# A change to a kernel

A Trainium2 kernel in raw Bass. Each change is traced through the code before it is run; then its result is given, and at the end why.

## The inputs

From the reference program:

~~~python
D_MODEL = 1024
BATCH = 1
SEQ = 512
DEPTH = 2
PLE_DIM = 256
MLA_HEADS = 8
MLA_NOPE = 64
MLA_ROPE = 32
MLA_V = 64
MLA_QK = MLA_NOPE + MLA_ROPE
MLA_Q_LORA = 384
MLA_KV_LORA = 128
ROPE_THETA = 10000.0
Q_BLOCK = 128
FNET_GROUPS = 4
GQA_Q_HEADS = 8
GQA_KV_HEADS = 2
GQA_GROUP = GQA_Q_HEADS // GQA_KV_HEADS
GQA_HEAD_DIM = 64
WINDOW = 128
WIN_BLOCK = 128
FFN_DIM = -(-8 * D_MODEL // (3 * 256)) * 256
RMS_EPS = 1e-6
IN_SPLITS = (MLA_Q_LORA, MLA_KV_LORA, MLA_ROPE,
             GQA_Q_HEADS * GQA_HEAD_DIM, GQA_KV_HEADS * GQA_HEAD_DIM, GQA_KV_HEADS * GQA_HEAD_DIM,
             D_MODEL, D_MODEL, D_MODEL)
IN_COLS = sum(IN_SPLITS)
HEAD_DIM = 64
A_HEADS = 8
B_HEADS = 4
DILATED_CONFIGS = ((128, 1), (512, 4), (2048, 16))
MAX_WINDOW = 2048
A_WIDTH = A_HEADS * HEAD_DIM
B_QK_WIDTH = B_HEADS * 2 * HEAD_DIM
B_V_WIDTH = B_HEADS * 2 * HEAD_DIM
ATTN_IN = 3 * A_WIDTH + 2 * B_QK_WIDTH + B_V_WIDTH
ATTN_OUT = A_WIDTH + B_V_WIDTH
LRU_WIDTH = D_MODEL
def setup_inputs(seed=0):
    out = dict(first_inputs(seed))
    for name, value in second_inputs(seed + 1).items():
        if name != "x":
            out[name + "_2"] = value
    return out
def setup_inputs(seed=0):
    import zlib
    import numpy as np
    out = dict(_drawn_inputs(seed))
    spreads = {}
    factors = {'mla_q_norm': 4.023,
     'gqa_sink': 5.316,
     'attn_norm_2': 6.695,
     'a_q_norm_2': 8.0,
     'a_k_norm_2': 8.0,
     'b_q_norm_2': 8.0,
     'b_k_norm_2': 8.0,
     'b_sub_norm_2': 8.0,
     'b_lam_q1_2': 7.848,
     'b_lam_k1_2': 8.0,
     'rec_norm_2': 8.0,
     'rec_conv_b_2': 5.307,
     'rec_gate_a_b_2': 58.297,
     'rec_gate_x_b_2': 56.971,
     'ffn_norm_2': 5.825,
     'ffn_conv_b_2': 8.0}
    for name, (base, spread) in spreads.items():
        noise = np.random.default_rng([zlib.crc32(name.encode()), seed]).standard_normal(out[name].shape)
        drawn = base * np.exp(spread * noise) if base else spread * noise
        out[name] = __import__('jax').numpy.asarray(drawn.astype(out[name].dtype))
    for name, factor in factors.items():
        out[name] = (out[name] * factor).astype(out[name].dtype)
    return out
~~~

## The kernel

This version passes the check below. Parts that the changes do not touch are left out, as marked.

~~~python
from contextlib import ExitStack
import numpy as np
import concourse.bass as bass
from concourse import mybir
P = 128
SEQ = 512
ST = SEQ // P
DM = 1024
DT = DM // P
LAYERS = 2
FFN1 = 2816
FT1 = FFN1 // P
FFN2 = 3 * DM
FT2 = FFN2 // P
MLA_H, MLA_QK, MLA_NOPE, MLA_ROPE, MLA_V = 8, 96, 64, 32, 64
# ... lines 16 to 27 left out
FGROUP = 256
# ... lines 29 to 43 left out
SLOTS = 4
BLOCKS = 8
AHEAD = 3
BANKS = 4
LAG = 3
# ... lines 49 to 56 left out
    at, n = {}, 0
# ... lines 58 to 67 left out
    for name, tiles in names:
        at[name] = n
# ... lines 70 to 72 left out
def unit_list():
# ... lines 74 to 77 left out
    def gates_and_branch(name, l, rows, gate, tiles=range(DT)):
# ... lines 79 to 104 left out
    def conv_ffn(l):
# ... lines 106 to 130 left out
class Stage:
    def __init__(self, kind, reps, units, tiles, per, *, u0, t0, base, rb=None, width=0, where=None, src=None, dst=None,
                 gain=None, n=0, stat=False, y=None, gy=None, t=0, made=None, kt=0, first=False, last=False, op=0, mode=None,
                 heads=0, comps=1, out=None, l=0, proj=None, rope=None, qk=None, att=None, norm=None, taps=0, ahead=None, put_off=False):
        self.kind, self.reps, self.units, self.tiles, self.per = kind, reps, units, tiles, per
        self.u0, self.t0, self.base = u0, t0, base
        self.rb, self.width, self.where = rb, width, where
        self.src, self.dst, self.gain, self.n, self.stat = src, dst, gain, n, stat
        self.y, self.gy, self.t, self.made, self.kt = y, gy, t, made, kt
# ... lines 140 to 146 stand in the diff
        return self.u0 + r * self.units + j
    def bank(self, k):
        if self.kind in HOSTS:
            k %= BANKS - 1
        return (self.t0 + k) % BANKS
    def use(self, k, r=0):
        if self.kind in HOSTS:
            n = BANKS - 1
            return (self.t0 + k % n) // BANKS + k // n
        return (self.t0 + k) // BANKS + r * (self.tiles // BANKS)
# ... lines 157 to 161 left out
def plan():
    steps, count = [], {}
    at = [0, 0]
    def add(kind, reps=1, units=0, tiles=0, per=(), **opt):
        st = Stage(kind, reps, units, tiles, dict(per), u0=at[0], t0=at[1], base=dict(count), **opt)
        at[0] += reps * units
        at[1] += reps * tiles
        for k, v in st.per.items():
            count[k] = count.get(k, 0) + reps * v
        steps.append(st)
        return st
    def norm(rb, width, where="now", ahead=None):
        per = {k: 1 for k in ("norm_summed", "mean_square_ready", "factors_ready")}
# ... lines 175 to 178 left out
        return add("norm", per=per, rb=rb, width=width, where=where, ahead=None if ahead is None else early(ahead))
    def early(k):
        EARLY.add(at[0] + k)
        return at[0] + k
    def operand(src, dst, gain, n, stat, y=None, gy=None, t=0, made=None, ahead=None):
        per = {"operand_hi_ready": n, "operand_ready": n}
# ... lines 185 to 195 stand in the diff
            per |= {"operand_hi_ready": 2, "operand_ready": 2}
        return add("branch", reps, 4, 4, per, kt=kt, src=src, first=first, last=last, op=op, norm=norms, t=t)
    def out_y(src, kt, y, op=None):
        n, op = -(-kt // BLOCKS), need(kt) if op is None else op
        add("zero", per={"sum_cleared": 1})
        return add("out_y", 2, 4 * n, 4, {"square_added": 4}, kt=kt, src=src, y=y, op=op, put_off=True)
    def residual(src, kt, gain):
        n, op = -(-kt // BLOCKS), need(kt)
        per = {}
# ... lines 205 to 211 left out
        per = {k: n for k in ("scores_ready", "exp_ready", "probs_ready", "probs_turned", "turned_copied")}
# ... lines 213 to 219 left out
    tables = add("tables1", per={"table_stepped": 16, "table_looked_up": 9})
    start = add("init", tiles=DT, per={"rows_turned": DT, "dft_hi_ready": 1, "dft_lo_ready": 1})
    for l in range(LAYERS):
        if l == 0:
# ... lines 224 to 233 stand in the diff
        attention("gqa", GQA_H // 2, "OC", l=l, proj=pr, made=fb)
        fb.tables = tables
        need_oc = need(GQA_H // 2)
        fb.cq = cq
        operand("CQ", "CQ", f"mla_q_norm{l}", QT, False, made=pr)
# ... lines 239 to 241 left out
        fb.proj.begun = True
        rp = add("rope", tiles=1, per={"rope_rotated": 1, "cos_applied": 1, "rope_added": 1, "rope_keys_doubled": 1, "rope_keys_spread": 1}, proj=pr)
        heads = add("mla_heads", units=5, tiles=20, per={"part_multiplied": 4 + 11, "rope_scaled": 1}, op=need_cq, made=cq)
        bm = add("branch_mla", units=2 * (DT - 2), tiles=16, per={"gate_ready": DT - 2, "product_ready": DT - 2}, kt=GQA_H // 2, src="OC", op=need_oc, t=2)
        attention("mla", MLA_H // 2, "OA", l=l, rope=rp, made=bm)
        bm.att.qk = heads
        branch(MLA_H // 2, "OA", False, True)
# ... lines 249 to 260 stand in the diff
        add("ple_in", tiles=2, per={"ple_turned": 2, "operand_hi_ready": 2, "operand_ready": 2}, made=load)
        out_y("F1", FT1, "YH", op)
        first = add("ple_first", units=1, tiles=4, per={"ple_projected": 3}, op=need(2), put_off=True)
# ... lines 264 to 275 stand in the diff
    diff = attention("banded", DIL_H // 2 + DIFF_H, "O2", l=0, qk=qk)
    sub = add("sub_norm", att=diff, per={"out_square_ready": 4, "out_squares_summed": 1, "out_mean_ready": 1, "out_factors_ready": 1, "out_factors_spread": 4, "out_scaled": 4, "operand_hi_ready": 4, "operand_ready": 4}, ahead=early(3))
    sub.res = residual("O2", DT, "ffn_norm_20")
    sub.res.halves = True
    def conv_ffn(l, gain):
# ... lines 281 to 290 left out
        per={"conv_begun": DT, "conv_tap_added": 3 * DT, "part_multiplied": 14, "gate_ready": DT, "decay_ready": DT, "tanh_ready": DT, "decay_squared": DT, "decay_rest_ready": DT, "root_ready": DT,
             "gated_input_ready": DT, "scan_input_ready": DT, "scan_done": DT, "product_ready": DT, "operand_hi_ready": 2 * DT, "operand_ready": 2 * DT},
# ... lines 293 to 298 left out
def build(nc, wall, wnyq, xin, pin, posi, posc, cols, consts, gmask, dft, dftc, dil, lamv, out_):
    with ExitStack() as ctx:
# ... lines 301 to 312 left out
        X = place("X", [P, DT, SEQ])
        h_at = base[0]
        HH, HL = place("HH", [P, DT, SEQ], F32R), place("HL", [P, DT, SEQ], F32R)
        YH = place("YH", [P, DT, SEQ], at=h_at + 16 * KB)
# ... lines 317 to 319 left out
        WLO = place("WLO", [P, SLOTS, BLOCKS * P], F32R, at=w_at)
        WHI = place("WHI", [P, SLOTS, BLOCKS * P], F32R)
# ... lines 322 to 329 left out
        RC = {k: place(f"RC{k}", [P, 16]) for k in "XYQK"}
# ... lines 331 to 348 left out
        def work(name, shape, at, dt=F32):
# ... lines 350 to 356 left out
        OBH, OBL = work("OBH", [P, DT, UH], 53, F32R), work("OBL", [P, DT, UH], 61.5, F32R)
        WF, WN, NY = work("WF", [P, FOLDED, 2 * FGROUPS * P], 70), work("WN", [P, DM], 78), work("NY", [P, UH], 82)
        MG = work("MG", [P, DT, SEQ], 84)
# ... lines 360 to 364 left out
        CQH, CQL = work("CQH", [P, 4, SEQ], 28, F32R), work("CQL", [P, 4, SEQ], 36, F32R)
        QA, KA, VA = work("QA", [P, MLA_H, SEQ], 10), work("KA", [P, MLA_H, SEQ], 44), work("VA", [P, ST, SEQ], 0)
        OCH, OCL = work("OCH", [P, 4, SEQ], 60, F32R), work("OCL", [P, 4, SEQ], 68, F32R)
        OAH, OAL = work("OAH", [P, 4, SEQ], 60, F32R), work("OAL", [P, 4, SEQ], 68, F32R)
        MGH, MGL = work("MGH", [P, DT, SEQ], 28, F32R), work("MGL", [P, DT, SEQ], 44, F32R)
        F1H, F1L = work("F1H", [P, FT1, SEQ], 0, F32R), work("F1L", [P, FT1, SEQ], 44, F32R)
        POH, POL, PROWS = work("POH", [P, 2, SEQ], 92, F32R), work("POL", [P, 2, SEQ], 96, F32R), work("PROWS", [P, ST, PLE], 88)
        YP = work("YP", [P, DT, SEQ], 16)
# ... lines 373 to 383 left out
        pair = {"H": (HH, HL), "OB": (OBH, OBL), "OC": (OCH, OCL), "OA": (OAH, OAL), "MG": (MGH, MGL), "CQ": (CQH, CQL),
                "F1": (F1H, F1L), "O2": (O2H, O2L), "F2": (F2H, F2L), "RO": (ROH, ROL)}
        source = {"X": X, "CQ": CQ, "YH": YH, "YP": YP}
        RB = {"X": RBX, "Q": RBQ, "K": RBK}
# ... lines 388 to 394 stand in the diff
        bank_free = [sem(f"bank_free{b}") for b in range(BANKS)]
        x_in = [sem(f"x_in{h}") for h in range(2)]
        const_in = sem("const_in")
        ld, pos_in, turn_in = sem("ld"), sem("pos_in"), sem("turn_in")
        cst = sem("cst")
        S = {}
# ... lines 401 to 404 left out
        for st in STEPS:
            for name in st.per:
                sig(name)
        def repeat(e, st, body, peel=0):
# ... lines 409 to 418 left out
        def col(name, t=0):
            c = COL[name] + t
            return COLS[:, c:c + 1] if isinstance(c, int) else COLS[:, bass.ds(c, 1)]
# ... lines 422 to 429 left out
        def probs_at(st, q, c=None):
# ... lines 431 to 451 left out
        def half(h, n=HD):
            return slice((h % 2) * n, (h % 2) * n + n)
        def placed(i):
            return i // 2 + 1, (i + 1) // 2
        def qk_bank(st, i):
# ... lines 457 to 464 stand in the diff
        def _(sp):
            rows = xin.rearrange("o (s p) d -> p (o s) d", p=P)
            for h in range(2):
                cut = slice(h * SEQ, (h + 1) * SEQ)
                sp.dma_start(XROWS[:, :, cut], rows[:, :, cut]).then_inc(x_in[h], 16)
# ... lines 470 to 473 left out
            for part in range(2):
                sp.dma_start(TDRAW[:, part, :], dftc[part]).then_inc(turn_in, 16)
            left = (NU - SLOTS) // SLOTS
            with sp.Fori(0, left) as i:
                for s in range(SLOTS):
                    sp.wait_ge(unit_used, i * SLOTS + s + 1)
                    sp.dma_start(WRAW[:, s, :], wall[bass.ds((i + 1) * SLOTS + s, 1)].rearrange("o p n -> (o p) n"))\
                      .then_inc(raw[s], 16)
            for u in range(SLOTS + left * SLOTS, NU):
                sp.wait_ge(unit_used, u - SLOTS + 1)
                sp.dma_start(WRAW[:, u % SLOTS, :], wall[u]).then_inc(raw[u % SLOTS], 16)
        @block.tensor
        def _(pe):
            def weights(u):
                pe.wait_ge(wt_lo, u + 1)
# ... lines 489 to 492 left out
            def tile(st, j, k, r, src, kt, k0=0, ready=None, start=True, stop=True):
# ... lines 494 to 497 left out
                hi, lo = src
                for i in range(kt):
                    if ready is not None:
                        pe.wait_ge(S["operand_ready"], ready + k0 + i + 1)
# ... lines 502 to 507 left out
            def norm_sum(st):
                if st.at("factor_rows_ready", 0) > 0:
                    pe.wait_ge(S["factor_rows_ready"], st.at("factor_rows_ready", 0))
                pe.wait_ge(S["square_added"], st.at("square_added", 0))
# ... lines 512 to 596 left out
                        tile_part(st, 2 * n, 3 * n, pair["H"], DT, 0, 2)
# ... lines 598 to 600 left out
                        tile_part(st, 2 * n, 3 * n, pair["H"], DT, 2, DT)
# ... lines 602 to 604 left out
                        tile_part(after, 0, 0, pair["H"], DT, 0, 3)
                        cq_sums(st.cq, att)
                    elif q == 2 * DT + 1:
                        tile_part(after, 0, 0, pair["H"], DT, 3, DT)
# ... lines 609 to 628 left out
                                tile(st, j, j, r, pair["H"], DT)
# ... lines 630 to 640 left out
                    tile(st, j, j, 0, pair["H"], DT)
# ... lines 642 to 646 left out
            def mla_heads(st):
                hi, lo = pair["CQ"]
# ... lines 649 to 670 left out
                for t in range(ST):
                    pe.wait_ge(bank_free[st.bank(k)], st.use(k))
                    at = slice(t * P, (t + 1) * P)
                    whi = WHI[:, s, :].rearrange("p (h c) -> p h c", c=P)[:, :, MLA_NOPE:P]
                    wlo = WLO[:, s, :].rearrange("p (h c) -> p h c", c=P)[:, :, MLA_NOPE:P]
# ... lines 676 to 680 left out
            def rope(st):
                pr = st.proj
# ... lines 683 to 686 left out
            def score_operands(st, g, c, t):
                a, b = spans(st.mode, t)
                at, ks, rows = slice(t * P, (t + 1) * P), slice(a * P, b * P), half(c)
# ... lines 690 to 778 left out
            def branch_mla(st):
                att = st.att
                attention_ready(att)
                pe.wait_ge(S["operand_ready"], st.op + st.kt)
# ... lines 783 to 791 left out
                        tile_part(st, 2 * r, 2 * r, pair["H"], DT, 4 * part_, 4 * part_ + 4)
# ... lines 793 to 805 left out
            def part(st, j, k, src, i, start, stop):
                s = st.unit(j) % SLOTS
                return three(ps[st.bank(k)][:, :], (slice(None), s, slice(i * P, i * P + P)), src[0][:, i, :], src[1][:, i, :],
                             start, stop)
# ... lines 810 to 824 stand in the diff
                mm.then_inc(unit_used, 1)
                if st.norm is not None:
                    norm_sum(st.norm)
                opened(st, 3)
# ... lines 829 to 835 left out
                    tile(st, j, j, 0, pair["H"], DT, ready=st.op if j == 0 else None)
# ... lines 837 to 840 left out
            def opening_fast(st):
                for j in range(2):
                    opened(st, j)
                for i in range(DT):
                    pe.wait_ge(S["operand_ready"], st.op + i + 1)
# ... lines 846 to 849 left out
                    for j in range(2):
                        mm = part(st, j, j, pair["H"], i, i == 0, i == DT - 1)
                        if i == DT - 1:
                            mm.then_inc(unit_used, 1)
                for j in range(2, 4):
                    tile(st, j, j, 0, pair["H"], DT)
# ... lines 856 to 862 stand in the diff
                repeat(pe, st, body, 1)
            def qkv(st):
                def body(r):
                    first = isinstance(r, int) and r == 0 and st.norm is not None
                    for m in range(st.units // 2):
# ... lines 868 to 878 stand in the diff
                                pe.wait_ge(bank_free[st.bank(k)], st.use(k, r))
                            o = ps[st.bank(k)][:, (s % 2) * 2 * P:(s % 2 + 1) * 2 * P].rearrange("p (a c) -> p a c", a=2)
                            for t in range(DT):
                                at = slice(s * P, (s + 1) * P)
                                whi, wlo = (w[:, s0:s0 + 2, t * P:(t + 1) * P] for w in (WHI, WLO))
                                pe.matmul(o, HH[:, t, at], whi, start=t == 0, stop=False)
                                pe.matmul(o, HH[:, t, at], wlo, start=False, stop=False)
                                mm = pe.matmul(o, HL[:, t, at], whi, start=False, stop=t == DT - 1)
                            if s == 1:
# ... lines 888 to 907 stand in the diff
                f = QK_ORDER[i]
                if i >= 8:
                    pe.wait_ge(S["placed_by_act"], placed(i - 8)[0])
                    pe.wait_ge(S["placed_by_dve"], placed(i - 8)[1])
# ... lines 912 to 922 left out
            def half_tile(st, j, part_):
                if part_ == 0:
                    opened(st, j)
                for i in range(4 * part_, 4 * part_ + 4):
                    pe.wait_ge(S["operand_ready"], st.op + i + 1)
# ... lines 928 to 956 left out
            def ple_rows(st, j, k0, m):
# ... lines 958 to 962 left out
                mm.then_inc(unit_used if m == 3 else S["ple_projected"], 1)
            def ple_first(st):
                pe.wait_ge(S["operand_ready"], st.op + 2)
# ... lines 966 to 972 left out
            def ple(st):
# ... lines 974 to 978 left out
                    tile(st, j, j + 3, 0, pair["H"], DT)
            def recurrent(st):
                def gates(j, k0, n0):
                    weights(st.unit(j))
                    sl = st.unit(j) % SLOTS
                    for m in range(4):
                        pe.wait_ge(S["operand_ready"], st.at("operand_ready", n0 + m + 1))
                        for g in range(2):
# ... lines 987 to 989 left out
                            three(ps[st.bank(k)][:, :], (slice(None), sl, slice(c, c + P)), XRH[:, n0 + m, :], XRL[:, n0 + m, :],
                                  True, True).then_inc(S["part_multiplied"] if 2 * m + g < 7 else unit_used, 1)
                opening_fast(st)
                tile(st, 4, 4, 0, pair["H"], DT)
                gates(5, 5, 0)
                for j in range(6, 11):
                    tile(st, j, j + 7, 0, pair["H"], DT)
                gates(11, 18, 4)
                for j in range(12, 18):
                    tile(st, j, j + 14, 0, pair["H"], DT)
# ... lines 1000 to 1018 left out
        def _(act):
            def split_early(n):
                s = n % SLOTS
                act.wait_ge(raw[s], 16 * (n // SLOTS + 1))
                act.activation(WHI[:, s, :], WRAW[:, s, :], ACT.Copy).then_inc(wt_hi, 1)
            def split_of(st, j, r=0):
# ... lines 1025 to 1028 left out
                if isinstance(r, int) and n + r * st.units in FOLDS:
                    f = FOLDS[n + r * st.units]
                    act.wait_ge(S["weights_folded"], 2 * f + 2)
                    act.activation(WHI[:, s, :], WF[:, f % FOLDED, :], ACT.Copy).then_inc(wt_hi, 1)
                    return
                act.wait_ge(raw[s], 16 * (n // SLOTS + 1) + r * (16 * (st.units // SLOTS)) if st.units % SLOTS == 0
                            else 16 * (n // SLOTS + 1))
                act.activation(WHI[:, s, :], WRAW[:, s, :], ACT.Copy).then_inc(wt_hi, 1)
            def square(st, src, i, r=0, done="square_ready", slot=None):
                if st.at("square_added", i - 1) > 0:
                    act.wait_ge(S["square_added"], st.at("square_added", i - 1, r))
                act.activation(SQ[:, i % 2 if slot is None else slot, :], src, ACT.Square)\
                   .then_inc(S[done] if isinstance(done, str) else done, 1)
# ... lines 1042 to 1045 left out
            def turns(st):
                act.wait_ge(turn_in, 16 * TURN_LOADS)
                act.activation(TDH[:, :, :], TDRAW[:, :, :], ACT.Copy).then_inc(S["dft_hi_ready"], 1)
# ... lines 1049 to 1054 left out
                act.wait_ge(S["table_stepped"], st.at("table_stepped", 11))
                act.activation(SIN[:, :], ANG[:, :], ACT.Sin).then_inc(S["table_looked_up"], 1)
                act.activation(TURN[:, :], ANG[:, :], ACT.Abs).then_inc(S["table_looked_up"], 1)
            def cosines(st):
# ... lines 1059 to 1064 stand in the diff
                    for k in range(4):
# ... lines 1066 to 1081 stand in the diff
            def norm(st):
                if st.ahead is not None:
                    split_early(st.ahead)
                if st.where == "columns":
# ... lines 1086 to 1089 left out
                act.activation(RB[st.rb][:, :], stat_ps[:, :], ACT.Copy).then_inc(S["factor_rows_ready"], 1)
            def fourier(st):
                for part in range(2):
                    act.dma_start(DFT[:, part, :, :], dft[part].rearrange("(s p) n -> p s n", p=P)).then_inc(S["dft_loaded"], 16)
                act.wait_ge(S["nyquist_cleared"], st.at("nyquist_cleared", 2))
                act.dma_start(WN[0:FGROUPS, :], wnyq[st.l]).then_inc(S["nyquist_loaded"], 16)
                for k in range(2 * ST):
                    pair_, s = k // ST, k % ST
                    act.wait_ge(S["channels_transformed"], st.at("channels_transformed", k + 1))
                    act.activation(PG[:, s, 2 * pair_:2 * pair_ + 2, :], ps[st.bank(k)][:, :].rearrange("p (g n) -> p g n", g=2),
                                   ACT.Copy, scale=RC["X"][:, s:s + 1]).then_inc(bank_free[st.bank(k)], 1)
                for i in range(2 * FGROUPS):
                    k = COLS_EVEN + i
                    act.wait_ge(S["tokens_transformed"], st.at("tokens_transformed", i + 1))
                    act.activation(OBH[:, i, :], ps[st.bank(k)][:, 0:UH], ACT.Copy).then_inc(S["operand_hi_ready"], 1)
                k = NYQUIST
                act.wait_ge(S["tokens_transformed"], st.at("tokens_transformed", 9))
                act.activation(NY[0:FGROUPS, :], ps[st.bank(k)][0:FGROUPS, 0:UH], ACT.Copy).then_inc(bank_free[st.bank(k)], 1)
            def fourier_branch(st):
                att = st.att
                for q in range(att.heads * ST + DEPTH + 1):
# ... lines 1111 to 1119 left out
                    if n < DT and not odd:
                        act.wait_ge(bank_free[st.bank(3 * n)], st.use(3 * n) + 1)
                        act.activation(GT[:, :], GT[:, :], ACT.Tanh, scale=0.5).then_inc(S["gate_ready"], 1)
                    elif n < DT:
# ... lines 1124 to 1127 left out
                        act.activation(TM[:, n % 2, 0:UH], ps[st.bank(k)][:, 0:UH], ACT.Copy, scale=0.5).then_inc(bank_free[st.bank(k)], 1)
                heads_hi(att, unit_used, st.unit(2 * DT - 1) + 1)
                act.wait_ge(wt_lo, FOLD_UNITS[DT * st.l + DT - 1] + 1)
                for k, bank in ((0, 5), (1, 4)):
                    act.wait_ge(S["cq_spread"], st.cq.at("cq_spread", k + 1))
                    act.activation((RBQ, RBK)[k][:, :], ps[bank][:, :], ACT.Copy).then_inc(S["cq_rows_ready"], 1)
# ... lines 1134 to 1140 left out
            def heads_hi(att, done, at):
                act.wait_ge(done, at)
                for g in range(att.heads):
# ... lines 1144 to 1148 left out
                    act.activation(pair[att.out][0][:, g, :], x, ACT.Copy).then_inc(S["operand_hi_ready"], 1)
# ... lines 1150 to 1211 left out
            def exponentials(st, q):
# ... lines 1213 to 1219 left out
                for c in range(2):
                    p = probs_at(st, q, c)
                    x, w_, scale = {"mla": (score_bank(st, q, c), w, MLA_QK ** -0.5), "gqa": (p, w + 1, 1.0)}.get(mode, (p, w, 1.0))
# ... lines 1223 to 1266 left out
                            act.activation(tile_of(t, HH), tile_of(t, X), ACT.Copy, scale=col(st.gain, t)).then_inc(S["operand_hi_ready"], 1)
                            act.activation(SQ[:, k % 2, :], tile_of(t, X), ACT.Square).then_inc(S["square_ready"], 1)
# ... lines 1269 to 1272 left out
            def swiglu(st):
                def body(r):
                    first = isinstance(r, int) and r == 0
# ... lines 1276 to 1283 left out
                            act.activation(tile_of(r * 2 + j // 2, F1H), TM[:, j // 2, :], ACT.Copy).then_inc(S["operand_hi_ready"], 1)
# ... lines 1285 to 1303 left out
            def ple(st):
# ... lines 1305 to 1330 left out
            def qkv(st):
                def body(r):
                    for m in range(st.units // 2):
                        split_of(st, 2 * m, r)
                        for s in range(ST):
# ... lines 1336 to 1342 left out
                            a = act.activation(dst, ps[st.bank(k)][:, (s % 2) * 2 * P:(s % 2 + 1) * 2 * P], ACT.Copy,
                                               scale=RC["X"][:, s:s + 1])
# ... lines 1345 to 1378 left out
            def conv_ffn(st):
# ... lines 1380 to 1389 left out
                            act.activation(tile_of(r * 2 + j // 2, F2H), SG[:, j, :], ACT.Copy).then_inc(S["operand_hi_ready"], 1)
# ... lines 1391 to 1489 left out
            does = dict(init=init, operand=operand, norm=norm, fourier=fourier, fourier_branch=fourier_branch, branch=branch, branch_mla=branch_mla, proj=proj, mla_heads=mla_heads,
                        rope=rope, attention=attention, out_y=out_y, residual=residual, swiglu=swiglu, ple_load=ple_load, ple_in=ple_in, ple_first=ple_first,
                        ple=ple, tables2_load=tables2_load, tables2=tables2, qkv=qkv, qk_norm=qk_norm, sub_norm=sub_norm, conv_ffn=conv_ffn,
# ... lines 1493 to 1497 left out
        def _(dve):
            def init(st):
# ... lines 1500 to 1502 left out
                for t in range(DT):
                    dve.wait_ge(S["rows_turned"], st.at("rows_turned", t + 1))
                    dve.tensor_copy(X[:, t, :], ps[st.bank(t)][:, :]).then_inc(bank_free[st.bank(t)], 1)
                dve.wait_ge(ld, 16)
            def turns(st):
                dve.wait_ge(S["dft_hi_ready"], st.at("dft_hi_ready", 1))
                dve.tensor_tensor(TDL[:, :, :], TDRAW[:, :, :], TDH[:, :, :].bitcast(F32), ALU.subtract).then_inc(S["dft_lo_ready"], 1)
# ... lines 1510 to 1540 left out
            def operand(st):
                src, (hi, lo) = source[st.src], pair[st.dst]
                if st.y:
                    dve.wait_ge(S["factors_spread"], st.at("factors_spread", 0))
# ... lines 1545 to 1565 stand in the diff
                        dve.wait_ge(S["square_ready"], st.at("square_ready", i + 1))
                        add_square(st, i, 0, i % 2)
            def norm(st):
                dve.wait_ge(S["norm_summed"], st.at("norm_summed", 1))
                if st.at("factor_rows_ready", 0) > 0:
                    dve.wait_ge(S["factor_rows_ready"], st.at("factor_rows_ready", 0))
                dve.tensor_scalar(VAR[:, 0:ST], stat_ps[:, 0:ST], 1.0 / st.width, EPS, ALU.mult, ALU.add).then_inc(S["mean_square_ready"], 1)
            def zero(st):
                dve.memset(ACC[:, :], 0.0).then_inc(S["sum_cleared"], 1)
            def add_square(st, k, r, slot):
                dve.wait_ge(S["square_added"], st.at("square_added", k, r))
                dve.wait_ge(S["sum_cleared"], st.at("sum_cleared", 1 if first_of(st) else 0))
                dve.tensor_tensor(ACC[:, :], ACC[:, :], SQ[:, slot, :], ALU.add).then_inc(S["square_added"], 1)
            def remainder(st, dst, src, k, r, gain=None):
                hi, lo = dst
                dve.wait_ge(S["operand_hi_ready"], st.at("operand_hi_ready", k, r))
                if gain is None:
                    dve.tensor_tensor(lo, src, hi.bitcast(F32), ALU.subtract).then_inc(S["operand_ready"], 1)
                else:
                    dve.scalar_tensor_tensor(lo, src, gain, hi.bitcast(F32), ALU.mult, ALU.subtract).then_inc(S["operand_ready"], 1)
# ... lines 1586 to 1589 left out
            def fold(n):
                f, s, half_ = FOLDS[n], n % SLOTS, FGROUPS * P
                dve.wait_ge(raw[s], 16 * (n // SLOTS + 1))
# ... lines 1593 to 1597 left out
            def fourier(st):
                for i in range(2 * FGROUPS):
                    k = COLS_EVEN + i
                    dve.wait_ge(S["operand_hi_ready"], st.at("operand_hi_ready", i + 1))
                    dve.tensor_tensor(OBL[:, i, :], ps[st.bank(k)][:, 0:UH], OBH[:, i, :].bitcast(F32), ALU.subtract)\
                       .then_inc(bank_free[st.bank(k)], 1)
            def fourier_branch(st):
# ... lines 1605 to 1607 left out
                for q in range(att.heads * ST + DEPTH + 1):
# ... lines 1609 to 1614 left out
                    if 1 <= n <= DT and not odd:
                        dve.wait_ge(S["gate_ready"], st.at("gate_ready", n))
                        dve.wait_ge(S["unfolded"], st.at("unfolded", n))
                        dve.wait_ge(bank_free[st.bank(3 * n - 2)], st.use(3 * n - 2) + 1)
                        dve.scalar_tensor_tensor(MG[:, n - 1, :], GT[:, :], 1.0, MG[:, n - 1, :], ALU.add, ALU.mult).then_inc(S["product_ready"], 1)
                    if q == 2 * DT:
                        dve.wait_ge(S["cq_summed"], st.cq.at("cq_summed", 1))
# ... lines 1622 to 1624 left out
                    if n < DT and not odd:
                        fold_of(st, 2 * n)
                        dve.wait_ge(unit_used, st.unit(2 * n) + 1)
                        if n:
                            dve.wait_ge(S["product_ready"], st.at("product_ready", n))
# ... lines 1630 to 1643 left out
            def heads_lo(att, split, uses):
                hi, lo = pair[att.out]
# ... lines 1646 to 1664 left out
                        dve.scalar_tensor_tensor(MG[:, t, :], TM[:, 0, :], 0.5, MG[:, t, :], ALU.mult, ALU.add).then_inc(S["product_ready"], 1)
# ... lines 1666 to 1696 left out
                        dve.tensor_tensor(tile_of(t, MG), tile_of(t, MG), TM[:, j // 2, :], ALU.add).then_inc(S["product_ready"], 1)
# ... lines 1698 to 1836 left out
            def swiglu(st):
# ... lines 1838 to 1848 left out
                        dve.tensor_tensor(TM[:, k, :], TM[:, k, :], SG[:, k, :], ALU.mult).then_inc(S["product_ready"], 1)
# ... lines 1850 to 1854 left out
                    dve.tensor_tensor(POL[:, t, :], ps[st.bank(t)][:, :], POH[:, t, :].bitcast(F32), ALU.subtract).then_inc(S["operand_ready"], 1)
                    dve.wait_ge(S["operand_ready"], st.at("operand_ready", t + 1))
                    dve.engine_nop().then_inc(bank_free[st.bank(t)], 1)
            def ple(st):
# ... lines 1859 to 1861 left out
                for n in range(DT):
                    gate, k = (n, n) if n < 4 else (n + 1, n + 4)
                    dve.wait_ge(bank_free[st.bank(k)], st.use(k) + 1)
                    rows = (st.made, n) if n < 4 else (st, n)
                    dve.wait_ge(bank_free[rows[0].bank(rows[1])], rows[0].use(rows[1]) + 1)
                    dve.tensor_tensor(YP[:, n, :], YP[:, n, :], SG[:, n % 4, :], ALU.mult).then_inc(S["product_ready"], 1)
# ... lines 1868 to 1908 left out
            def qkv(st):
# ... lines 1910 to 1953 left out
            def conv_ffn(st):
# ... lines 1955 to 1966 left out
                            dve.tensor_tensor(SG[:, j, :], conv_ps[j][:, :], SG[:, j - 1, :], ALU.mult).then_inc(S["product_ready"], 1)
# ... lines 1968 to 2004 left out
                    dve.tensor_tensor(GG[:, n, :], GG[:, n, :], RT[:, n, :], ALU.mult).then_inc(S["product_ready"], 1)
# ... lines 2006 to 2055 left out
            does = dict(init=init, operand=operand, norm=norm, zero=zero, fourier=fourier, fourier_branch=fourier_branch, branch=branch, branch_mla=branch_mla, proj=proj,
                        mla_heads=mla_heads, rope=rope, attention=attention, out_y=out_y, residual=residual, swiglu=swiglu,
                        ple_in=ple_in, ple=ple, tables2=tables2, qkv=qkv, qk_norm=qk_norm, sub_norm=sub_norm, zero_u=zero_u,
                        conv_ffn=conv_ffn, recurrent=recurrent)
# ... lines 2060 to 2063 left out
        def _(pool):
            def remainder_of(st, j, r=0):
# ... lines 2066 to 2074 left out
                pool.tensor_tensor(WLO[:, s, :], whole, WHI[:, s, :].bitcast(F32), ALU.subtract).then_inc(wt_lo, 1)
# ... lines 2076 to 2084 left out
            def units(st):
# ... lines 2086 to 2090 left out
                repeat(pool, st, body, st.reps if last or st.put_off else 1)
            def operand(st):
                src, (hi, lo) = source[st.src], pair[st.dst]
                if st.stat and not first_of(st):
# ... lines 2095 to 2107 stand in the diff
                            pool.wait_ge(S["square_added"], st.at("square_added", i))
                        pool.tensor_tensor(ACC[:, :], ACC[:, :], SQ[:, i % 2, :], ALU.add).then_inc(S["square_added"], 1)
                    if i in st.ahead:
                        remainder_early(st.ahead[i])
# ... lines 2112 to 2152 left out
            def fourier_branch(st):
                att = st.att
                pool.wait_ge(S["table_stepped"], st.tables.at("table_stepped", 16))
# ... lines 2156 to 2158 left out
                for q in range(att.heads * ST + 1):
# ... lines 2160 to 2163 left out
                    if q in (3, 4):
                        pool.wait_ge(S["cq_square_ready"], st.cq.at("cq_square_ready", q - 1))
                        if q == 4:
                            pool.wait_ge(S["cq_square_added"], st.cq.at("cq_square_added", 1))
# ... lines 2168 to 2170 left out
                pool.wait_ge(S["cq_mean_ready"], st.cq.at("cq_mean_ready", 2))
# ... lines 2172 to 2204 left out
    for n, (name, layer, r0, rows, c0, cols) in enumerate(UNITS):
# ... lines 2206 to 2237 left out
def tables():
# ... lines 2239 to 2253 left out
    scale = 1.0 / np.sqrt(SEQ * FGROUP)
# ... lines 2255 to 2280 left out
~~~

## The check

Each version is built for the chip and then run in the instruction-level simulator with its race detector on. The run must end, and the outputs must be finite and agree with the reference within bounds. A version can fail by a data race, a semaphore race, a deadlock, NaN or inf, wrong values, a read of memory that it has not written, or a refusal by the build. The simulator fills memory that was never written with NaN and refuses most reads of bytes that still belong to an earlier tile.

## Change 1, to the kernel above

~~~diff
--- before.py
+++ after.py
@@ -140,7 +140,7 @@
         self.first, self.last, self.op, self.mode, self.heads, self.comps = first, last, op, mode, heads, comps
         self.out, self.l, self.proj, self.rope, self.qk, self.att = out, l, proj, rope, qk, att
         self.norm, self.taps, self.ahead, self.put_off = norm, taps, ahead, put_off
-        self.tables, self.halves, self.begun, self.cq = None, False, False, None
+        self.tables, self.halves, self.begun, self.cq, self.op_hi = None, False, False, None, 0
     def at(self, signal, k, r=0):
         return self.base.get(signal, 0) + r * self.per.get(signal, 0) + k
     def unit(self, j, r=0):
@@ -185,11 +185,13 @@
         if stat:
             per |= {"square_ready": n, "sum_cleared": 1, "square_added": n}
         if y:
-            per |= {"update_ready": n, "residual_updated": n}
+            per |= {"update_ready": n, "residual_updated": n, "residual_kept": n}
         return add("operand", per=per, src=src, dst=dst, gain=gain, n=n, stat=stat, y=y, gy=gy, t=t, made=made,
                    ahead={k: early(v) if v >= AHEAD else v for k, v in (ahead or {}).items()})
     def need(kt):
         return count["operand_ready"] - kt
+    def need_hi(kt):
+        return count["operand_hi_ready"] - kt
     def branch(kt, src, first, last, op=None, norms=(), reps=4, t=0):
         op, per = need(kt) if op is None else op, {"gate_ready": 2} | ({} if first else {"product_ready": 2})
         if last:
@@ -224,10 +226,11 @@
             operand("X", "H", "norm_mix_pre0", DT, True, made=start, ahead={3: 0, 5: 1, 6: 2, 7: 3})
         else:
             operand("X", "H", f"norm_mix_pre{l}", DT, True, y="YP", gy=f"norm_ple{l - 1}", ahead={1: 3})
-        op = need(DT)
+        op, op_hi = need(DT), need_hi(DT)
         n = norm("X", DM, "inner", ahead=4)
         pr = add("proj", units=11, tiles=12, per={"keys_copied": 4, "values_turned": 1}, op=op, norm=n, made=start if l == 0 else None)
         pr.tables = tables if l == 0 else None
+        pr.op_hi = op_hi
         f = add("fourier", tiles=2 * ST + 2 * FGROUPS + 1, per={"channels_transformed": 8, "tokens_transformed": 9, "operand_hi_ready": 8, "dft_loaded": 32, "nyquist_cleared": 2, "nyquist_loaded": 16}, op=op, made=start, l=l)
         cq = add("cq_norms", per={"cq_square_ready": QT + 1, "cq_square_added": QT - 1, "cq_summed": 1, "cq_mean_ready": 2, "cq_factors_ready": 1, "cq_spread": 2, "cq_rows_ready": 2}, proj=pr)
         fb = add("fourier_branch", units=2 * DT, tiles=4 * DT, per={"weights_folded": 2 * DT, "gate_ready": DT, "unfolded": DT, "product_ready": DT}, made=f)
@@ -249,12 +252,12 @@
         out_y("MG", DT, "YH")
         norm("Y", DM)
         operand("X", "H", f"norm_ffn_pre{l}", DT, True, y="YH", gy=f"norm_mix_post{l}", ahead={1: 3})
-        op = need(DT)
+        op, op_hi = need(DT), need_hi(DT)
         n = norm("X", DM, "inner", ahead=4)
         load = add("ple_load", per={"ple_loaded": 16}, l=l)
         if l == LAYERS - 1:
             tables2 = add("tables2_load", per={"tables_loaded": 32})
-        add("swiglu", FT1 // 2, 4, 4, {"gate_ready": 2, "product_ready": 2, "operand_hi_ready": 2, "operand_ready": 2}, op=op, norm=n)
+        add("swiglu", FT1 // 2, 4, 4, {"gate_ready": 2, "product_ready": 2, "operand_hi_ready": 2, "operand_ready": 2}, op=op, norm=n).op_hi = op_hi
         op = need(FT1)
         if l == LAYERS - 1:
             add("tables2", per={"tables_stepped": 7, "table_exps_ready": 2, "decay_abs_ready": 1, "decay_stepped": LP_STEPS + 1}, made=tables2)
@@ -264,12 +267,14 @@
         first.norm = norm("Y", DM, "woven")
         operand("X", "H", None, DT, False, y="YH", gy=f"norm_ffn_post{l}", ahead={1: 3})
         add("zero", per={"sum_cleared": 1})
-        add("ple", units=9, tiles=12, per={"ple_projected": 3, "product_ready": DT, "square_ready": DT, "square_added": DT}, op=need(DT), made=first, put_off=True)
+        op_hi = need_hi(DT)
+        add("ple", units=9, tiles=12, per={"ple_projected": 3, "product_ready": DT, "square_ready": DT, "square_added": DT}, op=need(DT), made=first,
+            put_off=True).op_hi = op_hi
         norm("Y", DM)
     operand("X", "H", "attn_norm_20", DT, True, y="YP", gy=f"norm_ple{LAYERS - 1}", ahead={1: 3})
-    op = need(DT)
+    op, op_hi = need(DT), need_hi(DT)
     n = norm("X", DM, "columns")
-    add("qkv", 4, 4, 4, {"part_multiplied": 2}, op=op, norm=n)
+    add("qkv", 4, 4, 4, {"part_multiplied": 2}, op=op, norm=n).op_hi = op_hi
     v = add("qkv", 1, 8, 8, {"part_multiplied": 4, "qk_square_ready": 16, "qk_square_summed": 16, "qk_factors_stepped": 3, "qk_normed": 16}, n=8, op=op)
     qk = add("qk_norm", per={"qk_turned": 16, "placed_by_act": 8, "placed_by_dve": 8}, made=v)
     v.qk = qk
@@ -388,7 +393,7 @@
         ps = [ctx.enter_context(nc.psum_tensor(f"ps{b}", [P, SEQ], F32)) for b in range(8)]
         turn_ps, stat_ps = ps[6:8], ps[7]
         conv_ps = ps[4:8]
-        update_ps = ps[4:6]
+        update_ps = ps[4:7]
         raw = [sem(f"raw{s}") for s in range(SLOTS)]
         wt_hi, wt_lo = sem("wt_hi"), sem("wt_lo")
         unit_used = sem("unit_used")
@@ -457,8 +462,6 @@
             return ps[4 + i % 8] if i % 8 < 4 else ps[st.bank(i % 8 - 4)]
         def first_of(st):
             return st.made is not None and st.made.kind == "init"
-        def on_pool(st, i):
-            return st.y is not None and not st.gain and i % 2 == 1
         ROWS, COLS_EVEN, COLS_ODD, NYQUIST = 0, 2 * ST, 2 * ST + FGROUPS, 2 * ST + 2 * FGROUPS
         block = ctx.enter_context(nc.Block())
         @block.sync
@@ -810,15 +813,27 @@
             def opened(st, j):
                 weights(st.unit(j))
                 pe.wait_ge(bank_free[st.bank(j)], st.use(j))
+            def high(st, j, i):
+                k = st.unit(j) % SLOTS
+                at = (slice(None), k, slice(i * P, i * P + P))
+                pe.matmul(ps[st.bank(j)][:, :], WHI[at], HH[:, i, :], start=i == 0, stop=False)
+                pe.matmul(ps[st.bank(j)][:, :], WLO[at], HH[:, i, :], start=False, stop=False)
+            def low(st, j, i):
+                k = st.unit(j) % SLOTS
+                return pe.matmul(ps[st.bank(j)][:, :], WHI[:, k, i * P:i * P + P], HL[:, i, :], start=False, stop=i == DT - 1)
             def opening_slow(st):
                 for j in range(3):
                     opened(st, j)
                 for i in range(DT + LAG):
                     if i < DT:
-                        pe.wait_ge(S["operand_ready"], st.op + i + 1)
+                        pe.wait_ge(S["operand_hi_ready"], st.op_hi + i + 1)
                         for j in range(2):
-                            mm = part(st, j, j, pair["H"], i, i == 0, i == DT - 1)
-                            if i == DT - 1:
+                            high(st, j, i)
+                    if 1 <= i <= DT:
+                        pe.wait_ge(S["operand_ready"], st.op + i)
+                        for j in range(2):
+                            mm = low(st, j, i - 1)
+                            if i == DT:
                                 mm.then_inc(unit_used, 1)
                     if i >= LAG:
                         mm = part(st, 2, 2, pair["H"], i - LAG, i == LAG, i == DT + LAG - 1)
@@ -856,7 +871,7 @@
             def loop_h(st):
                 def body(r):
                     if isinstance(r, int) and r == 0:
-                        (opening_fast if st.kind == "conv_ffn" else opening_slow)(st)
+                        (opening_fast if st.op_hi == 0 else opening_slow)(st)
                         return
                     for j in range(4):
                         tile(st, j, j, r, pair["H"], DT)
@@ -868,11 +883,13 @@
                         if st.qk is not None and m == 3:
                             for i in range(4):
                                 turn_qk(st.qk, i)
+                        if first:
+                            if m == 0:
+                                weights(st.unit(1))
+                                opening_rows(st)
+                            continue
                         weights(st.unit(2 * m + 1, r))
                         s0 = st.unit(2 * m) % SLOTS
-                        if first and m == 0:
-                            opening_rows(st, s0)
-                            continue
                         for s in range(ST):
                             k = 2 * m + s // 2
                             if s % 2 == 0:
@@ -888,20 +905,39 @@
                                 mm.then_inc(S["part_multiplied"], 1)
                         mm.then_inc(unit_used, 2)
                 repeat(pe, st, body, 1)
-            def opening_rows(st, s0):
+            def opening_rows(st):
+                def rows(m, t, passes):
+                    s1 = st.unit(2 * m) % SLOTS
+                    whi, wlo = (w[:, s1:s1 + 2, t * P:(t + 1) * P] for w in (WHI, WLO))
+                    for s in range(ST):
+                        k = 2 * m + s // 2
+                        o = ps[st.bank(k)][:, (s % 2) * 2 * P:(s % 2 + 1) * 2 * P].rearrange("p (a c) -> p a c", a=2)
+                        at = slice(s * P, (s + 1) * P)
+                        if "high" in passes:
+                            pe.matmul(o, HH[:, t, at], whi, start=t == 0 and s % 2 == 0, stop=False, skip_group_check=True)
+                            mm = pe.matmul(o, HH[:, t, at], wlo, start=False, stop=False, skip_group_check=True)
+                        if "low" in passes:
+                            mm = pe.matmul(o, HL[:, t, at], whi, start=False, stop=t == DT - 1, skip_group_check=True)
+                            if s == 1 and t == DT - 1:
+                                mm.then_inc(S["part_multiplied"], 1)
+                    return mm
                 for k in range(2):
                     pe.wait_ge(bank_free[st.bank(k)], st.use(k))
-                for t in range(DT):
-                    pe.wait_ge(S["operand_ready"], st.op + t + 1)
-                    whi, wlo = (w[:, s0:s0 + 2, t * P:(t + 1) * P] for w in (WHI, WLO))
-                    for s in range(ST):
-                        o = ps[st.bank(s // 2)][:, (s % 2) * 2 * P:(s % 2 + 1) * 2 * P].rearrange("p (a c) -> p a c", a=2)
-                        at = slice(s * P, (s + 1) * P)
-                        pe.matmul(o, HH[:, t, at], whi, start=t == 0 and s % 2 == 0, stop=False, skip_group_check=True)
-                        pe.matmul(o, HH[:, t, at], wlo, start=False, stop=False, skip_group_check=True)
-                        mm = pe.matmul(o, HL[:, t, at], whi, start=False, stop=t == DT - 1, skip_group_check=True)
-                        if s == 1 and t == DT - 1:
-                            mm.then_inc(S["part_multiplied"], 1)
+                for t in range(DT + LAG):
+                    if t < DT:
+                        pe.wait_ge(S["operand_hi_ready"], st.op_hi + t + 1)
+                        rows(0, t, ("high",))
+                    if 1 <= t <= DT:
+                        pe.wait_ge(S["operand_ready"], st.op + t)
+                        mm = rows(0, t - 1, ("low",))
+                        if t == DT:
+                            mm.then_inc(unit_used, 2)
+                    if t == LAG:
+                        weights(st.unit(3))
+                        for k in range(2, 4):
+                            pe.wait_ge(bank_free[st.bank(k)], st.use(k))
+                    if t >= LAG:
+                        mm = rows(1, t - LAG, ("high", "low"))
                 mm.then_inc(unit_used, 2)
                 norm_sum(st.norm)
             def turn_qk(st, i):
@@ -1059,6 +1095,11 @@
                 act.wait_ge(S["table_stepped"], st.at("table_stepped", 12))
                 act.activation(COS[0:MLA_QK, :], TURN[0:MLA_QK, :], ACT.Sin).then_inc(S["table_looked_up"], 1)
                 act.activation(COS[MLA_QK:P, :], ANG[MLA_QK:P, :], ACT.Sin).then_inc(S["table_looked_up"], 1)
+            def kept(st, i):
+                act.wait_ge(S["operand_ready"], st.at("operand_ready", i + 1))
+                if st.stat:
+                    square(st, update_ps[i % 3][:, :], i)
+                act.activation(X[:, i, :], update_ps[i % 3][:, :], ACT.Copy).then_inc(S["residual_kept"], 1)
             def operand(st):
                 src, (hi, lo) = source[st.src], pair[st.dst]
                 if st.made is not None and st.made.kind == "proj":
@@ -1066,16 +1107,22 @@
                         act.wait_ge(bank_free[st.made.bank(k)], st.made.use(k) + 1)
                 for i in range(st.n):
                     t = st.t + i
+                    x = src[:, t, :]
                     if st.y:
                         act.wait_ge(S["residual_updated"], st.at("residual_updated", i + 1))
+                        x = update_ps[i % 3][:, :]
                     if first_of(st):
                         act.wait_ge(bank_free[st.made.bank(i)], st.made.use(i) + 1)
                     scale = dict(scale=col(st.gain, i)) if st.gain else {}
-                    act.activation(hi[:, t, :], src[:, t, :], ACT.Copy, **scale).then_inc(S["operand_hi_ready"], 1)
-                    if st.stat and not first_of(st):
-                        square(st, src[:, t, :], i)
+                    act.activation(hi[:, t, :], x, ACT.Copy, **scale).then_inc(S["operand_hi_ready"], 1)
+                    if st.stat and not first_of(st) and not st.y:
+                        square(st, x, i)
+                    if st.y and i:
+                        kept(st, i - 1)
                     if i in st.ahead:
                         split_early(st.ahead[i])
+                if st.y:
+                    kept(st, st.n - 1)
                 if first_of(st):
                     for i in range(st.n):
                         square(st, src[:, i, :], i)
@@ -1545,21 +1592,21 @@
                     dve.wait_ge(S["operand_ready"], st.at("operand_ready", 0))
                 for i in range(st.n + 1):
                     if st.y and i < st.n:
-                        dve.scalar_tensor_tensor(update_ps[i % 2][:, :], source[st.y][:, i, :], col(st.gy, i), stat_ps[:, :], ALU.mult,
-                                                 ALU.mult).then_inc(S["update_ready"], 1)
+                        now = update_ps[i % 3][:, :]
+                        if i > 2:
+                            dve.wait_ge(S["residual_kept"], st.at("residual_kept", i - 2))
+                        dve.scalar_tensor_tensor(now, source[st.y][:, i, :], col(st.gy, i), stat_ps[:, :], ALU.mult, ALU.mult).then_inc(S["update_ready"], 1)
                         dve.wait_ge(S["update_ready"], st.at("update_ready", i + 1))
-                        dve.tensor_tensor(X[:, i, :], X[:, i, :], update_ps[i % 2][:, :], ALU.add).then_inc(S["residual_updated"], 1)
-                    if i and not on_pool(st, i - 1):
+                        dve.tensor_tensor(now, X[:, i, :], now, ALU.add).then_inc(S["residual_updated"], 1)
+                    if i:
                         t = st.t + i - 1
-                        if i > 1 and on_pool(st, i - 2):
-                            dve.wait_ge(S["operand_ready"], st.at("operand_ready", i - 1))
                         dve.wait_ge(S["operand_hi_ready"], st.at("operand_hi_ready", i))
                         h = hi[:, t, :].bitcast(F32)
+                        x = update_ps[(i - 1) % 3][:, :] if st.y else src[:, t, :]
                         if st.gain:
-                            dve.scalar_tensor_tensor(lo[:, t, :], src[:, t, :], col(st.gain, i - 1), h, ALU.mult, ALU.subtract)\
-                               .then_inc(S["operand_ready"], 1)
+                            dve.scalar_tensor_tensor(lo[:, t, :], x, col(st.gain, i - 1), h, ALU.mult, ALU.subtract).then_inc(S["operand_ready"], 1)
                         else:
-                            dve.tensor_tensor(lo[:, t, :], src[:, t, :], h, ALU.subtract).then_inc(S["operand_ready"], 1)
+                            dve.tensor_tensor(lo[:, t, :], x, h, ALU.subtract).then_inc(S["operand_ready"], 1)
                 if first_of(st):
                     dve.memset(ACC[:, :], 0.0).then_inc(S["sum_cleared"], 1)
                     for i in range(st.n):
@@ -2095,13 +2142,6 @@
                     pool.memset(ACC[:, :], 0.0).then_inc(S["sum_cleared"], 1)
                     pool.wait_ge(S["sum_cleared"], st.at("sum_cleared", 1))
                 for i in range(st.n):
-                    if on_pool(st, i):
-                        t = st.t + i
-                        pool.wait_ge(S["operand_hi_ready"], st.at("operand_hi_ready", i + 1))
-                        if i and not on_pool(st, i - 1):
-                            pool.wait_ge(S["operand_ready"], st.at("operand_ready", i))
-                        h = hi[:, t, :].bitcast(F32)
-                        pool.tensor_tensor(lo[:, t, :], src[:, t, :], h, ALU.subtract).then_inc(S["operand_ready"], 1)
                     if st.stat and not first_of(st):
                         pool.wait_ge(S["square_ready"], st.at("square_ready", i + 1))
                         if i:
~~~

### Trace

1. Hunks in diff order:
 - `Stage` gains `op_hi`, default 0.
 - `operand` with `y` declares `residual_kept: n`. `need_hi` gives the base of `operand_hi_ready`.
 - `op_hi` is set on proj, swiglu, ple and the first qkv.
 - `update_ps` grows from `ps[4:6]` to `ps[4:7]`. `on_pool` goes.
 - PE: `high`/`low` split `opening_slow`. `loop_h` chooses its opening by `op_hi`. `opening_rows` now covers both unit pairs, m=0 and m=1.
 - ACT: `kept` squares and copies `update_ps` into X. The hi activation reads PSUM when `st.y`.
 - DVE: the new residual stays in `update_ps[i % 3]`. All lo parts are on DVE.
 - Pool: the odd lo parts are removed.

2. Counters. `need_hi(DT)` is `count["operand_hi_ready"] - 8`, taken just after the operand added its 8, so it equals that operand's base. For layer 0 proj it is 0, which is right. For ple, only `zero` lies between, and it adds no hi. `fourier` adds 8 hi and no ready, which is why a separate base is needed. `S[name]` is created from `st.per`, so `residual_kept` exists.

3. Does `st.op_hi == 0` send a stage to the wrong opening? `loop_h` formerly separated conv_ffn from the rest. conv_ffn never receives `op_hi`, so it stays fast. swiglu follows operands that have already counted hi, so its value is above 0 and it stays slow. Layer 0 proj has 0, but the test is inside `loop_h`; the proj body is left out.

4. `opening_slow`, 11 trips.
 - i=0: wait hi 1, then `high` for j=0,1 with `start=True`, each in its own bank.
 - i=1: wait hi 2, `high` tile 1; wait ready 1, `low` tile 0.
 - i=3: as before, plus `part` for j=2 on tile 0. Ready 3 is already met.
 - i=8: no `high`; wait ready 8, `low` tile 7 with `stop`, and `unit_used` +1 for each of j=0,1.
 - i=10: tile 7 of j=2.
 Each bank receives 24 products and one start. `low` comes after `high` of the same tile, and the sum is order-free apart from rounding. HL tile i-1 is read after its ready count.

5. `opening_rows`, LAG 3.
 - t=0: for m=0, the start is on s=0 and s=2, once per bank. By the Trainium skill's PSUM page, such a start clears the bits of the whole 2 KiB bank, so s=1 and s=3 overwrite on first touch and then add. No second start falls in that bank.
 - t=3: `weights(st.unit(3))`, wait for banks k=2,3, then m=1 tile 0 begins with its own starts on those two banks.
 - t=8: m=0 `low` tile 7. s=1 adds `part_multiplied` 1, and s=3 adds `unit_used` 2.
 - t=10: m=1 tile 7 gives `part_multiplied` 2, then `unit_used` 4.
 The declared `part_multiplied: 2` is met, and the order of events matches the old one. The body does `continue` for m=1, so nothing is multiplied twice.

6. Can the wait on unit 3 at t=3 block, since it now precedes `norm_sum`? The operand before it has `ahead={1: 3}`, and `early` gives the next stage's unit 3. ACT runs `split_early` in trip 1, and Pool runs `remainder_early` in its trip 1. Pool's trip 1 needs square 2, which needs ready 2, and neither needs the norm. Units 0 to 2 are split by lines left out. The raw load of unit 3 needs only unit -1 of the stage used, which belongs to ple. Unit 4 waits for unit 0, released at t=8 without needing unit 4. No cycle shows.

7. Operand handshake with y.
 - DVE i=0: update into ps[4], wait `update_ready` 1, add X into ps[4], `residual_updated` 1.
 - ACT i=0: hi from ps[4].
 - DVE i=1: ps[5], `residual_updated` 2; wait hi 1; lo 0 from ps[4], ready 1.
 - ACT i=1: hi 1, then `kept(0)` waits ready 1, squares ps[4] and copies it to X[0], kept 1.
 - DVE i=2: ps[6]. i=3: wait kept 1, reuse ps[4]. i=7: wait kept 5, i.e. tile 4, whose bank is 4%3=1 = 7%3.
 - i=8: lo 7; ACT's final `kept(7)` waits ready 8.
 ACT's trip 2 needs `residual_updated` 3, issued before DVE's kept wait in trip 3. No circular wait appears.

8. Does a bank meet two engines at once? The PSUM page makes even two reads collide. Bank i%3: the DVE write ends at `residual_updated`; ACT hi follows; DVE lo waits for hi; ACT square and copy wait for ready; the next DVE write waits for kept. Every handover has a wait. The square precedes the copy on ACT, whose queue that page calls strict FIFO, so kept also covers the square. stat_ps is ps[7], outside the three.

9. Is ps[6], which is also `turn_ps[0]`, free at first write? DVE first waits `factors_spread` at its base, after the norm's PE work on `turn_ps`/`stat_ps`. Other printed users (`conv_ps`) are in conv_ffn, far away. At the end, tile 5 leaves ps[6] and tile 7 leaves ps[5]; `norm_sum` waits for all 8 `square_added`, beyond square 7. Only the copy of tile 7 can still read ps[5], while the norm uses stat_ps. Later users of banks 4 and 5, such as `cq_rows_ready`, come after more ACT work. Left-out attention lines are not judged.

10. X now lands late. Who reads it early? hi, lo and square all read `update_ps`. ACT's write of X[i] follows ready i+1, which follows DVE's read of X[i]. The next operand's DVE reads of X[0..4] are covered by kept 5, waited for in the previous operand; tiles 5 to 7 by that operand's own trip 3 wait for base+1. The `residual` stage reads X after a whole attention and many ACT results.

11. YH sits at `h_at + 16 * KB`, exactly HL. DVE trip i reads YH[i] and then writes HL[i-1]; YH[i-1] was read a trip earlier and `update_ready` waited. With Pool gone, this holds more tightly than before.

12. Operand legality. `tensor_tensor(now, X, now)` has one PSUM input; lo has PSUM x and SBUF h; the update has YH in SBUF and stat_ps in PSUM. All respect the limit of one PSUM tensor input. All outputs into PSUM are fp32. ACT may read PSUM. Pool touches only SBUF. Its ready waits went with its own writes; all increments of `operand_ready` in this stage are DVE's, in order.

13. Forecast: nothing found fails. The riskiest access is DVE rewriting `update_ps[i % 3]` in trip 3, closed by `dve.wait_ge(S["residual_kept"], st.at("residual_kept", i - 2))`. The remaining doubt lies in unseen users of ps[6] and unseen callers of `opening_slow`.

Verdict before the run: it passes the check (chance of passing: 83 in 100).

### Result

The version passed the check.

## Why change 1 passed

A near version failed with a data race:

~~~text
PsumBankConflict: PSUM bank conflict (core 0): DVE READ(ps4) and the earlier Activation READ(ps4) both use PSUM bank 4, partitions 0-31, and nothing orders them: the earlier instruction is Activation instruction #334 and engine DVE is only synchronized with Activation instructions through #332.
Prior Instruction I-12655 : ACT Activation out=[dt.float32@X_51_set:[[4096, 128], [1, 512]]] in=[dt.float32@ps4_set:[[512, 128], [1, 512]], 0, 1, 0] func=ActivationFunctionType.Copy  update:S[residual_kept]++1
[cut]
~~~

From that version to this one:

~~~diff
--- before.py
+++ after.py
@@ -1096,4 +1096,9 @@
                 act.activation(COS[0:MLA_QK, :], TURN[0:MLA_QK, :], ACT.Sin).then_inc(S["table_looked_up"], 1)
                 act.activation(COS[MLA_QK:P, :], ANG[MLA_QK:P, :], ACT.Sin).then_inc(S["table_looked_up"], 1)
+            def kept(st, i):
+                act.wait_ge(S["operand_ready"], st.at("operand_ready", i + 1))
+                if st.stat:
+                    square(st, update_ps[i % 3][:, :], i)
+                act.activation(X[:, i, :], update_ps[i % 3][:, :], ACT.Copy).then_inc(S["residual_kept"], 1)
             def operand(st):
                 src, (hi, lo) = source[st.src], pair[st.dst]
@@ -1111,10 +1116,12 @@
                     scale = dict(scale=col(st.gain, i)) if st.gain else {}
                     act.activation(hi[:, t, :], x, ACT.Copy, **scale).then_inc(S["operand_hi_ready"], 1)
-                    if st.stat and not first_of(st):
+                    if st.stat and not first_of(st) and not st.y:
                         square(st, x, i)
-                    if st.y:
-                        act.activation(X[:, i, :], x, ACT.Copy).then_inc(S["residual_kept"], 1)
+                    if st.y and i:
+                        kept(st, i - 1)
                     if i in st.ahead:
                         split_early(st.ahead[i])
+                if st.y:
+                    kept(st, st.n - 1)
                 if first_of(st):
                     for i in range(st.n):
~~~

The easiest place to break is a PSUM bank of `update_ps` that ACT and DVE both read after `residual_updated`. DVE's `lo` reads it after waiting for `operand_hi_ready`, and that wait alone does not hold the read against ACT's later square and copy from the bank.

In `kept`, `act.wait_ge(S["operand_ready"], st.at("operand_ready", i + 1))` puts ACT's square and its copy into X behind that DVE read. DVE then reuses the bank only after `residual_kept`.

The near version had no such wait: directly after the `hi` activation, ACT squared and copied into X. Its message names a DVE read of ps4 and the earlier ACT Copy into X, #334, which increments `residual_kept`, with DVE synchronized only through #332. That #332 is the `hi` activation and the DVE read is `lo` is likely; the message names neither.

The rule is in the message, and the Trainium skill's PSUM page agrees: two engines on one bank and quadrant collide, reads against reads included, so that version would also be at risk on the chip (not run). In the kernel before the change, ACT and DVE took these reads from X in SBUF, which has no such bank rule.

Deferring `kept(st, i - 1)` by one trip issues the next tile's `hi` before ACT waits for the previous tile's `lo`.

The trace in hindsight. Step 8 decided it: "ACT square and copy wait for ready" is the very order the near version lacked, and step 7's hand run shows the added wait closes no cycle.

Step 5 is false in "the order of events matches the old one": the old `opening_rows` ran `norm_sum(st.norm)` after m=0 and before the m=1 products, while the new one runs it after both. Its counts recompute correctly: `part_multiplied` 2 and `unit_used` 4.

Step 6 rested on left-out lines for units 0 to 2, step 3 for the proj body, and step 9 for other users of banks 4 to 6. Step 9 is also wrong that `conv_ps` covers the other printed users of ps[6]: the diff's context prints the return line of `qk_bank`, whose `ps[4 + i % 8]` is ps[6] when `i % 8` is 2. The pass settles those doubts for the simulator only.

To carry over. When an operand read by both ACT and DVE moves from SBUF into PSUM, check every pair of accesses to its bank for a wait, reads against reads included, and not only writes against reads.
